# A change to a kernel

A Trainium2 kernel in raw Bass. Each change is traced through the code before it is run; then its result is given, and at the end why.

## The inputs

From the reference program:

~~~python
D_MODEL = 1024
BATCH = 1
SEQ = 256
DEPTH = 2
GRID_W = 64
CTX_LEN = 256
N_MIXERS = 3
NORM_EPS = 1e-6
CHUNK = 64
GLA_HEADS = 4
GLA_KEY = D_MODEL // 2
GLA_VAL = D_MODEL
GLA_DK = GLA_KEY // GLA_HEADS
GLA_DV = GLA_VAL // GLA_HEADS
GLA_RANK = 16
GLA_GATE_NORM = 16.0
GLA_IN = 2 * GLA_KEY + 2 * GLA_VAL + 2 * GLA_RANK
RW_HEAD = 64
RW_HEADS = D_MODEL // RW_HEAD
RW_DECAY_LORA = 64
RW_A_LORA = 64
RW_G_LORA = 160
RW_GN_EPS = 64e-5
MB_INNER = 2 * D_MODEL
MB_HEADDIM = 64
MB_HEADS = MB_INNER // MB_HEADDIM
MB_GROUPS = 4
MB_HPG = MB_HEADS // MB_GROUPS
MB_STATE = 128
MB_BC = MB_GROUPS * MB_STATE
MB_CONV_W = 5
MB_CONV_CH = MB_INNER + 2 * MB_BC
MB_IN = 2 * MB_INNER + 2 * MB_BC + 2 * MB_HEADS
D_FF = 2816
N_EXPERTS = 8
TOP_K = 2
D_FF_EXPERT = 3584
N_GLA = len(range(0, DEPTH, N_MIXERS))
N_RWKV = len(range(1, DEPTH, N_MIXERS))
N_MAMBA = len(range(2, DEPTH, N_MIXERS))
N_DENSE = len(range(0, DEPTH, 2))
N_MOE = len(range(1, DEPTH, 2))
~~~

The reference program's inputs, by name, type and shape:

~~~text
x: float32 [1, 256, 1024]
c: float32 [1, 1024]
ctx: float32 [1, 256, 1024]
c_ctx: float32 [1024]
mod_w: float32 [2, 1024, 6144]
mod_b: float32 [2, 6144]
norm_g: float32 [2, 4, 1024]
gla_w_in: float32 [1, 1024, 3104]
gla_w_g2: float32 [1, 2, 16, 512]
gla_b_g: float32 [1, 2, 512]
gla_norm_g: float32 [1, 256]
gla_w_out: float32 [1, 1024, 1024]
rw_mu: float32 [1, 6, 1024]
rw_w_rkv: float32 [1, 3, 1024, 1024]
rw_w_o: float32 [1, 1024, 1024]
rw_w0: float32 [1, 2, 1024]
rw_w1: float32 [1, 2, 1024, 64]
rw_w2: float32 [1, 2, 64, 1024]
rw_a0: float32 [1, 2, 1024]
rw_a1: float32 [1, 2, 1024, 64]
rw_a2: float32 [1, 2, 64, 1024]
rw_g1: float32 [1, 1024, 160]
rw_g2: float32 [1, 160, 1024]
rw_k_k: float32 [1, 1024]
rw_k_a: float32 [1, 1024]
rw_r_k: float32 [1, 16, 64]
rw_ln_g: float32 [1, 1024]
rw_ln_b: float32 [1, 1024]
mb_w_in: float32 [0, 1024, 5184]
mb_conv_w: float32 [0, 5, 3072]
mb_conv_b: float32 [0, 3072]
mb_dt_bias: float32 [0, 2, 32]
mb_a_log: float32 [0, 2, 32]
mb_d: float32 [0, 32]
mb_norm_g: float32 [0, 2048]
mb_w_out: float32 [0, 2048, 1024]
ff_w_gu: float32 [1, 1024, 5632]
ff_w_d: float32 [1, 2816, 1024]
moe_router: float32 [1, 1024, 8]
moe_w_gu: float32 [1, 8, 1024, 7168]
moe_w_d: float32 [1, 8, 3584, 1024]
~~~

## The kernel

This version passes the check below. Parts that the changes do not touch are left out, as marked.

~~~python
import concourse.bass as bass
from concourse import mybir
from contextlib import ExitStack
import numpy as np
F32 = mybir.dt.float32
ALU = mybir.AluOpType
ACT = mybir.ActivationFunctionType
AX = mybir.AxisListType
P = 128
D = 1024
KT = D // P
SEG = 256
TOK = 2 * SEG
CH = 64
NCH = TOK // CH
EPS = 1e-6
GH, GDK, GDV, GRANK = 4, 128, 256, 16
GKEY, GVAL = GH * GDK, GH * GDV
DFF = 2816
FT = DFF // P
RING = 6
SLOT = 2048
PACKS = [[("mod_b", 96), ("c", 8), ("c_ctx", 8), ("gla_b_g", 8), ("gla_norm_g", 2)],
         [("norm_g", 64), ("rw_mu", 48), ("rw_w0", 16)],
         [("rw_a0", 16), ("rw_k_k", 8), ("rw_k_a", 8), ("rw_r_k", 8), ("rw_ln_g", 8), ("rw_ln_b", 8)]]
VEC = {}
# ... lines 27 to 29 left out
        VEC[_name] = _n * P + _row
        _row += _rows
HP = D // P
SC = SEG // CH
GW = 64
GRK = 160
DECAY = float(np.exp(-0.5))
# ... lines 37 to 42 left out
GCOLS = 896
GT_N = GCOLS // P
# ... lines 45 to 48 left out
def hybrid_backbone(nc, A, out):
    ctx = ExitStack()
    with ctx:
        def sb(name, cols):
            return ctx.enter_context(nc.sbuf_tensor(name, [P, cols], F32))
        def sem(name):
            return ctx.enter_context(nc.semaphore(name))
        X = sb("x_stream", KT * TOK)[:, :].rearrange("p (k t) -> p k t", k=KT)
        ARENA = 32000
        ring_arena = sb("ring_arena", RING * SLOT + ARENA)
        ring, arena = ring_arena[:, 0:RING * SLOT], ring_arena[:, RING * SLOT:]
        vecs = sb("vecs", 3 * P)
        mods = sb("mods", 2 * 96)
        totals = sb("totals", NCH)
        gain = sb("gain", 2 * 4 * 16)
        ident = sb("ident", P)
        ones = sb("ones", P)
# ... lines 66 to 75 stand in the diff
            n = 1
            for d in dims:
                n *= d
            assert off + n <= ARENA, (off, n)
            v = arena[:, off:off + n]
            if len(dims) == 2:
                return v.rearrange("p (a b) -> p a b", a=dims[0])
            if len(dims) == 3:
                return v.rearrange("p (a b c) -> p a b c", a=dims[0], b=dims[1])
            return v
# ... lines 86 to 90 left out
        K = at(6144, GH, TOK)
        V = at(8192, 4, GVAL)
        O1 = at(8192, KT, TOK)
        R = at(12288, KT, TOK)
        GL = at(16384, TOK)
        LA = at(16896, GH, TOK)
# ... lines 97 to 104 left out
        ST = at(20480, 2, GDV)
# ... lines 106 to 113 left out
        KK, KEY = at(0, SC, HP, CH), at(2048, SC, HP, CH)
        AA = [at(4096 + 2048 * d, SC, HP, CH) for d in range(2)]
# ... lines 116 to 123 stand in the diff
        LW1, LA1, LG1 = at(25088, KT, P), at(26112, KT, P), at(27136, KT, GRK)
        LW2, LA2 = at(28416, D), at(29440, D)
        G1 = at(30464, SEG)
        G2 = masks2[0:GRK - P, 0:SEG]
        LM = [[at(30720 + 64 * (2 * m + q), CH) for q in range(2)] for m in range(6)]
# ... lines 129 to 152 stand in the diff
        HTM = at(4096, 2, D)
# ... lines 154 to 163 left out
        SS, MEAN_SQ, FIN_STD, FIN_RSTD = at(15552, 2, 2), at(15560, 2), at(15568, 2), at(15576, 2)
# ... lines 165 to 180 left out
        S = {n: sem(n) for n in (
# ... lines 182 to 184 left out
            "pj pj_out gla_prep_v gla_prep_s kd_t kd_t_out "
# ... lines 186 to 192 stand in the diff
            c = 96 * layer + 2 * (8 * j + k) + (1 - sg)
# ... lines 194 to 200 left out
        def second_items(eng, item):
            eng.wait_ge(S["route"], 1)
            with eng.Fori(0, MORE_ITEMS) as x:
                over = eng.value_load(more_i[0:1, bass.ds(x, 1)], min_val=0, max_val=1)
                with eng.If(over > 0):
                    item(eng.value_load(more_i[0:1, bass.ds(x + MORE_ITEMS, 1)], min_val=0, max_val=MORE_PARTS - 1), x + NE)
# ... lines 207 to 212 stand in the diff
            return slice(SEG * sg, SEG * sg + SEG)
# ... lines 214 to 221 stand in the diff
        N_SMALL = 2
# ... lines 223 to 225 left out
        chunks, frees, first = [], [], {}
# ... lines 227 to 253 left out
        PJ1 = [49, 49 + 50]
        PROJ_END = [49 + 50, 49 + 50 + 60]
        KEY_PJ = [p + 34 for p in PJ1]
        MIX_DONE = [PJ1[sg] + n for sg, ns in enumerate(((1, 18, 42, 50), (1, 18, 42, 50, 58, 60))) for n in ns]
        for sg in range(2):
# ... lines 259 to 275 stand in the diff
            def value(self, lat, i, name):
                n = len(self.steps[lat])
# ... lines 278 to 284 stand in the diff
            return v.rearrange("p (k n) -> p k n", k=k)
# ... lines 286 to 289 left out
        def _(sp):
            for n, name in enumerate(("ctx", "x")):
                sp.dma_start(x_tm[:, 2 * n:2 * n + 2, :],
                             A[name][0].rearrange("(t p) d -> p t d", p=P)).then_inc(S["x_in"], 16)
# ... lines 294 to 303 left out
            for cid, src in enumerate(chunks):
# ... lines 305 to 310 left out
                kk, cc = src.shape[1], src.shape[2]
                dst = ring[:, (cid % RING) * SLOT:(cid % RING) * SLOT + kk * cc].rearrange("p (k n) -> p k n", k=kk)
# ... lines 313 to 346 left out
        def _(pool):
            g = nc.gpsimd
            n = [0]
            def link(ins):
                n[0] += 1
                ins.then_inc(S["p_chain"], 1)
                pool.wait_ge(S["p_chain"], n[0])
# ... lines 354 to 375 left out
            for q in range(2):
                rows = slice(CH * q, CH * q + CH)
                def select(v, op, base, mult, pattern):
                    g.affine_select(out=v[rows], in_=v[rows], compare_op=op, fill=0.0, base=base,
                                    pattern=pattern, channel_multiplier=mult).then_inc(S["masks1"], 1)
                    count[0] += 1
# ... lines 382 to 388 stand in the diff
                    link(g.memset(HEAD_ONES[CH:P, CH:P], 1.0))
                select(STRICT[0], ALU.is_gt, 0, -1, [[1, CH]])
                select(STRICT[1], ALU.is_gt, 0, 1, [[-1, CH]])
                select(INCL[0], ALU.is_ge, 0, -1, [[1, CH]])
                select(INCL[1], ALU.is_ge, 0, 1, [[-1, CH]])
                select(EYE2, ALU.is_equal, 0, 1, [[-1, CH]])
                for m in range(6):
                    h, b, nb = 2 ** m, 2 ** (m + 1), CH // 2 ** (m + 1)
                    for w in range(2):
                        cols = LM[m][w].rearrange("p (n z) -> p n z", z=b)
                        link(g.memset(cols[rows, :, (0 if w == 0 else h):(h if w == 0 else b)], 0.0))
                        lo = h if w == 1 else 0
# ... lines 401 to 434 left out
        def _(pe):
# ... lines 436 to 540 left out
            pe.wait_ge(S["pj_out"], tile[0])
# ... lines 542 to 639 left out
            def segment(sg):
# ... lines 641 to 644 left out
                    pe.wait_ge(S["pj_out"], tile[0])
# ... lines 646 to 657 left out
                if sg:
                    project(first["rw_r1"], mix(sg), SEG, 4)
                    src = mix(sg)
                    hidden(LG1[:, :, 0:P], P, src)
# ... lines 662 to 723 stand in the diff
                pe.wait_ge(dv_s[d], DVS.before(1, SC))
            for p in range(HP):
                pe.wait_ge(S["u_ready"], p + 1)
                if p >= 2:
                    pe.wait_ge(S["b_out"], p - 1)
                T.matmul(by_chunk(ps[p % 2]), HEAD_ONES[:, :], U1[:, :, p, :], start=True, stop=True).then_inc(S["b_mm"], 1)
# ... lines 730 to 756 left out
            pe.wait_ge(S["pj_out"], tile[0])
# ... lines 758 to 859 left out
        def _(act):
            C = nc.scalar
            n_link = [0]
            def link(ins):
                n_link[0] += 1
                ins.then_inc(S["s_chain"], 1)
                act.wait_ge(S["s_chain"], n_link[0])
# ... lines 867 to 913 left out
                act.wait_ge(S["pj_out"], tile[0])
# ... lines 915 to 951 left out
            act.wait_ge(S["pj_out"], tile[0])
# ... lines 953 to 970 left out
            def norm_root(sg, p):
                act.wait_ge(S["kn_max"], HP * sg + p + 1)
                q = slice((p % 2) * TOK, (p % 2) * TOK + SEG)
                C.activation(ntmp[:, q], ntmp[:, q], ACT.Sqrt).then_inc(S["kn_sqrt"], 1)
            def segment(sg):
# ... lines 976 to 978 left out
                for hid, func, base, dst in ((WL, ACT.Tanh, "rw_w0", SG), (AL, ACT.Copy, "rw_a0", AA)):
                    empty(hid[:, :], func, width=SEG)
                    for d in range(2):
# ... lines 982 to 987 stand in the diff
                    if p >= 2:
                        act.wait_ge(S["kn_mm"], HP * sg + p - 1)
                    col = VEC["rw_k_k"] + p
                    C.activation(sq[:, (p % 2) * TOK:(p % 2) * TOK + SEG], ps[n % 6][:, 0:SEG], ACT.Square,
                                 scale=vecs[:, col:col + 1]).then_inc(S["k_sq"], 1)
# ... lines 993 to 999 left out
                if sg:
                    for p in range(HP):
                        empty(pairs(RR, p), width=SEG)
                    empty(G1[:, :], ACT.Sigmoid, width=SEG)
# ... lines 1004 to 1045 stand in the diff
                    act.wait_ge(dv_s[d], DVS.before(sg, SC))
            for p in range(HP):
                act.wait_ge(S["mean_sub"], p + 1)
                if p >= 2:
                    act.wait_ge(S["var_mm"], p - 1)
                C.activation(sq[:, (p % 2) * TOK:(p % 2) * TOK + SEG], pairs(YY, p), ACT.Square).then_inc(S["var_sq"], 1)
                act.wait_ge(S["var_mm"], p + 1)
# ... lines 1053 to 1057 left out
            act.wait_ge(S["pj_out"], tile[0])
# ... lines 1059 to 1105 left out
        def _(dve):
            Vv = nc.vector
            n_link = [0]
            def link(ins):
                n_link[0] += 1
                ins.then_inc(S["v_chain"], 1)
                dve.wait_ge(S["v_chain"], n_link[0])
# ... lines 1113 to 1291 left out
            def segment(sg):
# ... lines 1293 to 1295 left out
                for j in (1, 4, 2, 3, 0, 5)[:4 + 2 * sg]:
# ... lines 1297 to 1300 left out
                    for k in range(KT):
                        col = VEC["rw_mu"] + KT * j + k
# ... lines 1303 to 1310 stand in the diff
                for p in range(HP + 1):
                    if p < HP:
                        q = slice((p % 2) * TOK, (p % 2) * TOK + SEG)
                        dve.wait_ge(S["kn_mm"], HP * sg + p + 1)
                        if p >= 2:
                            dve.wait_ge(S["kn_rcp"], HP * sg + p - 1)
                        Vv.tensor_scalar(ntmp[:, q], ps[6 + p % 2][:, 0:SEG], 1e-24, None, ALU.max).then_inc(S["kn_max"], 1)
                    if p >= 1:
                        o = p - 1
                        q = slice((o % 2) * TOK, (o % 2) * TOK + SEG)
                        dve.wait_ge(S["kn_sqrt"], HP * sg + o + 1)
                        dve.wait_ge(S["kn_done"], HP * sg + o)
                        Vv.reciprocal(rstd[:, 0:SEG], ntmp[:, q]).then_inc(S["kn_rcp"], 1)
                        dve.wait_ge(S["kn_rcp"], HP * sg + o + 1)
                        dve.wait_ge(S["pj_out"], KEY_PJ[sg] + o + 1)
                        col = VEC["rw_k_k"] + o
# ... lines 1327 to 1447 stand in the diff
                dve.wait_ge(S["b_mm"], p + 1)
                Vv.tensor_tensor(VT[:, :, p, :], VT[:, :, p, :], bank3(p % 2), ALU.mult).then_inc(S["b_out"], 1)
            for p in range(HP):
                dve.wait_ge(S["mean_mm"], p + 1)
                Vv.scalar_tensor_tensor(YY[:, :, p, :], bank3(2 + p % 2), -1.0 / CH, YY[:, :, p, :],
                                        ALU.mult, ALU.add).then_inc(S["mean_sub"], 1)
# ... lines 1454 to 1457 left out
                Vv.tensor_tensor(y, y, rstd[:, 0:SEG].rearrange("p (c t) -> p c t", c=SC), ALU.mult).then_inc(S["yn"], 1)
# ... lines 1459 to 1464 left out
                Vv.tensor_tensor(y, y, bank3(6 + p % 2), ALU.mult).then_inc(S["o_in"], 1)
# ... lines 1466 to 1589 left out
~~~

## The check

Each version is built for the chip and then run in the instruction-level simulator with its race detector on. The run must end, and the outputs must be finite and agree with the reference within bounds. A version can fail by a data race, a semaphore race, a deadlock, NaN or inf, wrong values, a read of memory that it has not written, or a refusal by the build. The simulator fills memory that was never written with NaN and refuses most reads of bytes that still belong to an earlier tile.

## Change 1, to the kernel above

~~~diff
--- before.py
+++ after.py
@@ -66,10 +66,10 @@
         chunk_reset = sb("chunk_reset", TOK)
         masks2 = sb("masks2", 2 * P)
         mask_fwd, mask_bwd = masks2[:, 0:P], masks2[:, P:2 * P]
-        sq = sb("sq", 2 * TOK)
+        sqn = sb("sq_ntmp", 4 * TOK)
+        sq, ntmp = sqn[:, 0:2 * TOK], sqn[:, 2 * TOK:4 * TOK]
         std = sb("std", TOK)
         rstd = sb("rstd", TOK)
-        ntmp = sb("ntmp", 2 * TOK)
         banks = ctx.enter_context(nc.psum_tensor("banks", [P, 8 * 512], F32))
         ps = [banks[:, 512 * i:512 * i + 512] for i in range(8)]
         def at(off, *dims):
@@ -116,8 +116,10 @@
         SG = [at(8192 + 2048 * d, SC, HP, CH) for d in range(2)]
         VT = at(12288, SC, HP, CH)
         RR = at(14336, SC, HP, CH)
-        YY = at(16384, SC, HP, CH)
+        YY = at(22528, SC, HP, CH)
         XX = at(16384, KT, SEG)
+        KD = [at(16384, SC, HP, CH), KEY]
+        KD_TMP = at(18432, SC, HP, CH)
         HS = at(18432, KT, SEG)
         XJ = [at(20480 + 2048 * n, KT, SEG) for n in range(2)]
         WL, AL = at(24576, SEG), at(24832, SEG)
@@ -129,24 +131,27 @@
         STRICT = [at(30720 + 64 * (12 + q), CH) for q in range(2)]
         INCL = [at(30720 + 64 * (14 + q), CH) for q in range(2)]
         EYE2 = at(30720 + 64 * 16, CH)
+        EYES = EYE2.unsqueeze(1).to_broadcast([P, HP, CH])
         HEAD_ONES = at(31808, P)
-        PC = [at(31936 + 8 * d, HP) for d in range(2)]
-        KAM = at(31952, HP)
+        KAM = at(31968, HP)
         def by_pair(v):
             return v.rearrange("p (a b) -> p a b", a=HP)
-        scan_tiles = [by_pair(arena[:, 18432 + 512 * n:18432 + 512 * n + 512]) for n in range(22)]
+        scan_tiles = [by_pair(arena[:, 18432 + 512 * n:18432 + 512 * n + 512]) for n in range(22) if not 8 <= n < 12]
         scan_tiles += [by_pair(ring[:, 512 * n:512 * n + 512]) for n in range(RING * SLOT // 512)]
-        scan_tiles += [by_pair(v[:, 512 * n:512 * n + 512]) for v in (sq, ntmp) for n in range(2)]
+        def double(n):
+            return ring[:, 512 * n:512 * n + 1024].rearrange("p (a b) -> p a b", a=HP)
         WORK = []
-        SCAN_NAMES = ("B", "K", "T", "TT", "X", "A0", "A1", "R", "Bt", "Kt", "Vt", "Lak", "Mrb", "Mrk", "W", "SA",
-                      "NT1", "NT2", "NT3", "NT4", "NT5", "t", "kka")
+        ring_tiles, arena_tiles = scan_tiles[18:], scan_tiles[:18]
+        RING_NAMES = ("S", "SL", "TT6", "S5")
+        ARENA_NAMES = ("Bt0", "Bt1", "Kt", "Lak", "Mrb", "Mrk", "W", "SA", "R")
         for d in range(2):
-            WORK.append(dict(zip(SCAN_NAMES, scan_tiles[d::2])))
-            WORK[d]["sum"] = by_pair((std, rstd)[d][:, :])
-            WORK[d]["e2"] = WORK[d]["sum"]
-            WORK[d]["e3"] = X[:, :, CH * (2 + d):CH * (2 + d) + CH]
+            WORK.append({name: double(8 * d + 2 * n) for n, name in enumerate(("AI0", "AI1", "Z0", "ZT"))})
+            WORK[d].update(zip(RING_NAMES, ring_tiles[16 + d::2]))
+            WORK[d].update(zip(ARENA_NAMES, arena_tiles[d::2]))
             WORK[d]["ST"] = X[:, :, CH * d:CH * d + CH]
-        U1 = at(4096, SC, HP, CH)
+        V_TOK = [by_pair(std[:, :]), by_pair(rstd[:, :])] + [X[:, :, CH * (2 + n):CH * (2 + n) + CH] for n in range(2)]
+        U1 = sqn[:, :].rearrange("p (c a b) -> p c a b", c=SC, a=HP)
+        E3 = [at(25088, SC, HP, CH), at(28416, SC, HP, CH)]
         GW2A, GW2B = at(18432, D), at(19456, D)
         O3 = at(20480, KT, SEG)
         H3 = at(2048, KT, SEG)
@@ -186,7 +191,7 @@
             "att att_out att_m sup snew sinter y_out fn_sq fn_ss fn_std fn_done "
             "ff_sil ff_hid ffd ffd_out "
             "rw_small mix_ready k_sq kn_mm kn_max kn_sqrt kn_rcp kn_done masks1 "
-            "st_zero u_ready b_mm b_out mean_mm mean_sub var_sq var_mm var_std yn gate_mm o_in "
+            "sums e3 e2 keys_b ident_a ident_z vt vt_out st_zero u_ready b_mm b_out mean_mm mean_sub var_sq var_mm var_std yn gate_mm o_in "
             "h_tm h_tm_out rt_in logits ex_in ex_out sel pos route pg xg xg_out sil hh pwt pwt_out yd_out sc sc_out res_t res_out gain_diag gain_mm gain_out fin_ss fin_ms fin_std gu_used wd_used "
             "v_chain s_chain p_chain out_t out_c stored").split()}
         def mod(layer, j, k, sg):
@@ -207,6 +212,12 @@
             return eng.value_load(more_i[0:1, 2 * MORE_ITEMS:2 * MORE_ITEMS + 1], min_val=NE, max_val=NE + MORE_ITEMS)
         def two_banks(b):
             return banks[:, 512 * b:512 * b + 1024].rearrange("p (a b) -> p a b", a=HP)
+        def scan_banks(d, half):
+            return two_banks(4 * d + 2 * half)
+        def pick(v, d, g):
+            return v[:, g % SC if d == 0 else SC - 1 - g % SC, :, :]
+        def flat4(v):
+            return v[:, :, :, :].rearrange("p c a b -> p (c a b)")
         def by_chunk(bank):
             return bank[:, 0:SEG].rearrange("p (c t) -> p c t", c=SC)
         def tok_cols(sg):
@@ -214,8 +225,12 @@
         pe_s = [sem(f"scan_pe{d}") for d in range(2)]
         dv_s = [sem(f"scan_dve{d}") for d in range(2)]
         ac_s = [sem(f"scan_act{d}") for d in range(2)]
-        pre_v = [sem(f"pre_dve{d}") for d in range(2)]
-        pre_s = [sem(f"pre_act{d}") for d in range(2)]
+        fr_s = [sem(f"scan_front{d}") for d in range(2)]
+        lv_s = [sem(f"level_pe{d}") for d in range(2)]
+        zv_s = [sem(f"level_dve{d}") for d in range(2)]
+        za_s = [sem(f"level_act{d}") for d in range(2)]
+        raw_pe = [sem(f"scan_raw_pe{d}") for d in range(2)]
+        bt_act = [sem(f"scan_bt_act{d}") for d in range(2)]
         w_in = [sem(f"w_in{i}") for i in range(RING)]
         gu_in = [sem(f"gu_in{i}") for i in range(GU_RING)]
         wd_in = [sem(f"wd_in{i}") for i in range(WD_RING)]
@@ -259,17 +274,15 @@
             for n, name in ((1, "k"), (2, "v"), (0, "r"))[:2 + sg]:
                 stream(f"rw_{name}{sg}", cols256(rkv[n], 4), "pj", PJ1[sg] + 34 + 8 * "kvr".index(name), 2)
         stream("rw_o", cols256(A["rw_w_o"][0], 4), "pj", PROJ_END[1], 2)
-        levels = range(1, 6)
-        PE_STEPS, DV_STEPS, AC_STEPS = [], [], []
+        PE_STEPS, DV_STEPS, AC_STEPS, FR_STEPS = [], [], [], []
         for lat in range(2):
-            PE_STEPS.append(["Vt", "NT", "Lak"] + ["Mrb", "Mrk"] * lat + ["Bt", "Kt", "T0"]
-                            + [x for l in levels for x in [f"X{l}"] + [f"TX{l}"] * (l < 5) + [f"TXT{l}"]]
-                            + ["W", "SA"] + ["y"] * lat + ["U"])
-            DV_STEPS.append(["kka", "B"] + ["R"] * lat + ["PC", "t1", "t2", "t3", "K", "TT0", "TT", "NT1", "Lak"]
-                            + ["Mrb", "Mrk"] * lat
-                            + ["NT2", "NT3", "NT4", "NT5"] + [x for l in levels for x in [f"T{l}"] * (l < 5) + [f"TT{l}"]]
-                            + ["y"] * lat + ["U", "ST"])
-            AC_STEPS.append(["Vt", "Bt", "Kt", "T0"] + [f"X{l}" for l in levels] + ["W", "SA"])
+            PE_STEPS.append(["PK"] + ["Mrb"] * lat + ["LakV", "W"] + ["Mrk"] * lat + ["SA"] + ["y0", "y"] * lat + ["U"])
+            DV_STEPS.append(["Lak"] + ["Mrb", "Mrk", "y"] * lat + ["U", "ST"])
+            AC_STEPS.append(["Kt", "W", "SA"])
+            FR_STEPS.append(["A0", "A"] + ["R"] * lat)
+        LV_STEPS = [[f"L{l}" for l in range(6)]] * 2
+        ZV_STEPS = [["Z0a", "Z0b"] + [f"{x}{l}" for l in range(5) for x in "St"] + ["S5a", "S5b"]] * 2
+        ZA_STEPS = [[f"C{l}" for l in range(6)]] * 2
         class Steps:
             def __init__(self, steps, sems):
                 self.steps, self.sems = steps, sems
@@ -278,7 +291,8 @@
                 return SC * len(self.steps[0]) * lat + i * n + self.steps[lat].index(name) + 1
             def before(self, lat, i):
                 return SC * len(self.steps[0]) * lat + i * len(self.steps[lat])
-        PES, DVS, ACS = Steps(PE_STEPS, pe_s), Steps(DV_STEPS, dv_s), Steps(AC_STEPS, ac_s)
+        PES, DVS, ACS, FRS = Steps(PE_STEPS, pe_s), Steps(DV_STEPS, dv_s), Steps(AC_STEPS, ac_s), Steps(FR_STEPS, fr_s)
+        LVS, ZVS, ZAS = Steps(LV_STEPS, lv_s), Steps(ZV_STEPS, zv_s), Steps(ZA_STEPS, za_s)
         all_scanned = SC * (len(PE_STEPS[0]) + len(PE_STEPS[1]))
         def slot(cid, k):
             v = ring[:, (cid % RING) * SLOT:(cid % RING + 1) * SLOT]
@@ -382,7 +396,9 @@
                     pool.wait_ge(S["masks1"], count[0])
                 if q == 0:
                     count = [0]
-                    for v in [x for m in LM for x in m] + STRICT + INCL + [EYE2]:
+                    for v in [x for m in LM for x in m]:
+                        link(g.memset(v, -1.0))
+                    for v in STRICT + INCL + [EYE2]:
                         link(g.memset(v, 1.0))
                     link(g.memset(HEAD_ONES[:, :], 0.0))
                     link(g.memset(HEAD_ONES[0:CH, 0:CH], 1.0))
@@ -662,62 +678,106 @@
                     hidden(LG1[:, :, P:GRK], GRK - P, src)
                 pe.wait_ge(S["pj_out"], tile[0])
                 pe.wait_ge(S["kn_done"], HP * (sg + 1))
+            rows = [slice(0, CH), slice(CH, P)]
+            def heads(d, half, lhs, rhs, cross, first=True, last=True):
+                bank = scan_banks(d, half)
+                for p in range(HP):
+                    for r in range(2):
+                        x = rhs[rows[r], p, :]
+                        ins = T.matmul(bank[rows[1 - r if cross and p >= HP // 2 else r], p, 0:x.shape[-1]],
+                                       lhs[rows[r], p, :], x, start=first and p % (HP // 2) == 0, stop=last,
+                                       skip_group_check=True)
+                return ins
+            def raw(d, g):
+                pe.wait_ge(fr_s[d], FRS.value(g // SC, g % SC, "A"))
+                heads(d, 0, pick(AA[d], d, g), WORK[d][f"AI{g % 2}"], True).then_inc(raw_pe[d], 1)
+            def level(d, lat, i, l):
+                w = WORK[d]
+                if l == 0:
+                    pe.wait_ge(zv_s[d], ZVS.value(lat, i, "t0"))
+                    pe.wait_ge(bt_act[d], SC * lat + i + 1)
+                    heads(d, 0, w["SL"], w["Z0"], True).then_inc(lv_s[d], 1)
+                elif l < 5:
+                    pe.wait_ge(zv_s[d], ZVS.value(lat, i, f"t{l}"))
+                    pe.wait_ge(za_s[d], ZAS.value(lat, i, f"C{l - 1}"))
+                    heads(d, 0, w["SL"], w["ZT"], True).then_inc(lv_s[d], 1)
+                else:
+                    pe.wait_ge(zv_s[d], ZVS.value(lat, i, "S5b"))
+                    pe.wait_ge(za_s[d], ZAS.value(lat, i, "C4"))
+                    pe.wait_ge(ac_s[d], ACS.value(lat, i, "W"))
+                    if lat:
+                        pe.wait_ge(dv_s[d], DVS.value(lat, i, "Mrk"))
+                    heads(d, 1, w["S5"], w["ZT"][:, :, CH:2 * CH], True).then_inc(lv_s[d], 1)
             def scan(lat, i):
-                bank = [ps[4 * d:4 * d + 4] for d in range(2)]
-                rows = [slice(0, CH), slice(CH, P)]
-                both = range(2)
                 w = WORK
-                def heads(d, b, terms, need):
-                    for c, n in need:
-                        pe.wait_ge(c.sems[d], c.value(lat, i, n))
-                    for p in range(HP):
-                        for q, (lhs, rhs) in enumerate(terms):
-                            for r in rows:
-                                ins = T.matmul(bank[d][b][r, p * CH:p * CH + CH], lhs[r, p, :],
-                                               EYE2[r, :] if rhs is None else rhs[r, p, :],
-                                               start=(q == 0), stop=(q == len(terms) - 1))
-                    ins.then_inc(pe_s[d], 1)
-                A = [w[d][f"A{i % 2}"] for d in both]
-                for d in both:
-                    heads(d, 3, [(VT[:, i if d == 0 else SC - 1 - i], None)], [])
-                for d in both:
-                    heads(d, 0, [(w[d]["B"], A[d])], [(DVS, "B")])
-                    heads(d, 1, [(w[d]["K"], A[d])], [(DVS, "K")])
+                g = SC * lat + i
+                AI = [w[d][f"AI{g % 2}"] for d in range(2)]
+                KX = [pick(KD[d], d, g) for d in range(2)]
+                V = [V_TOK[i], V_TOK[SC - 1 - i]]
+                def levels(l):
+                    for d in range(2):
+                        level(d, lat, i, l)
+                levels(0)
+                for d in range(2):
+                    pe.wait_ge(dv_s[d], DVS.before(lat, i))
+                    heads(d, 1, KX[d], AI[d], True).then_inc(pe_s[d], 1)
+                levels(1)
+                if i < 2:
+                    for d in range(2):
+                        pe.wait_ge(dv_s[d], DVS.value(lat, i, "Lak"))
+                        heads(d, 1, VT[:, i if d == 0 else SC - 1 - i], EYES, True).then_inc(S["vt"], 1)
                 if lat:
-                    for d in both:
-                        heads(d, 2, [(w[d]["B"], w[d]["R"])], [])
-                        heads(d, 3, [(w[d]["K"], w[d]["R"])], [(ACS, "Vt")])
-                for d in both:
-                    heads(d, 1, [(w[d]["B"], None)], [(DVS, "Lak")])
-                    heads(d, 2, [(w[d]["K"], None)], [(DVS, "Mrb")] if lat else [])
-                for d in both:
-                    heads(d, 3, [(w[d]["TT"], None)], [(DVS, "Mrk")] if lat else [(DVS, "TT"), (ACS, "Vt")])
-                for l in levels:
-                    for d in both:
-                        if l == 1:
-                            heads(d, 0, [(w[d]["NT1"], w[d]["T"])], [(DVS, "NT5"), (ACS, "T0")])
-                        else:
-                            heads(d, 0, [(w[d][f"NT{l}"], w[d]["T"])], [(DVS, f"T{l - 1}")])
-                    for d in both:
-                        if l < 5:
-                            heads(d, 1, [(w[d]["TT"], w[d]["X"])], [(ACS, f"X{l}")] + ([(DVS, f"TT{l - 1}")] if l > 1 else []))
-                            heads(d, 2, [(w[d]["X"], w[d]["TT"])], [])
-                        else:
-                            heads(d, 2, [(w[d]["X"], w[d]["TT"])], [(ACS, "X5"), (DVS, "TT4")])
-                for d in both:
-                    pe.wait_ge(dv_s[d], DVS.before(lat, i))
-                    heads(d, 3, [(A[d], w[d]["ST"]), (w[d]["Lak"], w[d]["Vt"])], [])
-                for d in both:
-                    heads(d, 0, [(w[d]["TT"], w[d]["W"])], [(ACS, "W"), (DVS, "TT5")])
-                for d in both:
+                    for d in range(2):
+                        pe.wait_ge(dv_s[d], DVS.value(lat, i, "Lak"))
+                        if i < 2:
+                            pe.wait_ge(S["vt_out"], 4 + 2 * i + d + 1)
+                        pe.wait_ge(fr_s[d], FRS.value(lat, i, "R"))
+                        heads(d, 1, pick(AA[d], d, g), w[d]["R"], True).then_inc(pe_s[d], 1)
+                levels(2)
+                pe.wait_ge(S["vt_out"], 4 * lat + 2 * min(i, 1) + 2)
+                for d in range(2):
+                    pe.wait_ge(dv_s[d], DVS.value(lat, i, "Mrb" if lat else "Lak"))
+                    heads(d, 1, w[d]["Lak"], V[d], False, last=False).then_inc(pe_s[d], 1)
+                levels(3)
+                for d in range(2):
+                    pe.wait_ge(pe_s[d], PES.value(lat, i, "LakV"))
+                    heads(d, 1, AI[d][:, :, 0:CH], w[d]["ST"], True, first=False).then_inc(pe_s[d], 1)
+                levels(4)
+                if lat:
+                    for d in range(2):
+                        pe.wait_ge(ac_s[d], ACS.value(lat, i, "W"))
+                        heads(d, 1, KX[d], w[d]["R"], True).then_inc(pe_s[d], 1)
+                levels(5)
+                if i < SC - 1:
+                    for d in range(2):
+                        raw(d, g + 1)
+                for d in range(2):
+                    pe.wait_ge(za_s[d], ZAS.value(lat, i, "C5"))
+                    heads(d, 1, w[d]["TT6"], w[d]["W"], False).then_inc(pe_s[d], 1)
+                if lat:
+                    for d in range(2):
+                        pe.wait_ge(ac_s[d], ACS.value(lat, i, "SA"))
+                        heads(d, 1, w[d]["ST"], w[d]["R"], False, last=False).then_inc(pe_s[d], 1)
+                    for d in range(2):
+                        pe.wait_ge(pe_s[d], PES.value(lat, i, "y0"))
+                        heads(d, 1, V[d], w[d]["Mrk"], True, first=False, last=False)
+                        heads(d, 1, w[d]["SA"], w[d]["Mrb"], True, first=False).then_inc(pe_s[d], 1)
+                for d in range(2):
                     if lat:
-                        heads(d, 1, [(w[d]["ST"], w[d]["R"]), (w[d]["SA"], w[d]["Mrb"]), (w[d]["Vt"], w[d]["Mrk"])],
-                              [(ACS, "SA")])
-                    heads(d, 2, [(w[d]["Bt"], w[d]["SA"]), (w[d]["Kt"], w[d]["Vt"])], [(ACS, "SA")])
+                        pe.wait_ge(dv_s[d], DVS.value(lat, i, "y"))
+                    else:
+                        pe.wait_ge(ac_s[d], ACS.value(lat, i, "SA"))
+                    heads(d, 1, w[d]["Kt"], V[d], True, last=False)
+                    heads(d, 1, w[d][f"Bt{g % 2}"], w[d]["SA"], True, first=False).then_inc(pe_s[d], 1)
             for sg in range(2):
                 segment(sg)
                 if sg == 0:
                     pe.wait_ge(S["st_zero"], 2)
+                pe.wait_ge(S["keys_b"], 4 * (sg + 1))
+                pe.wait_ge(S["ident_a"], 2 * (sg + 1))
+                for d in range(2):
+                    raw(d, SC * sg)
+                pe.wait_ge(S["ident_z"], 6 * (sg + 1))
                 for i in range(SC):
                     scan(sg, i)
             for d in range(2):
@@ -982,6 +1042,12 @@
                         for p in range(HP):
                             col = VEC[base] + HP * d + p
                             empty(pairs(dst[d], p), ACT.Sigmoid, width=SEG, bias=vecs[:, col:col + 1])
+                for d in range(2):
+                    act.wait_ge(S["sums"], 2 * SC * sg + SC * (d + 1))
+                    C.activation(flat4(E3[d]), flat4(SG[d]), ACT.Exp, scale=DECAY).then_inc(S["e3"], 1)
+                for d in range(2):
+                    act.wait_ge(S["e3"], 2 * sg + d + 1)
+                    C.activation(flat4(SG[d]), flat4(SG[d]), ACT.Exp, scale=-DECAY).then_inc(S["e2"], 1)
                 for p in range(HP):
                     n = tile[0]
                     act.wait_ge(S["pj"], n + 1)
@@ -1004,42 +1070,55 @@
                     empty(G2, ACT.Sigmoid, rows=GRK - P, width=SEG)
                 act.wait_ge(S["pj_out"], tile[0])
                 act.wait_ge(S["kn_done"], HP * (sg + 1))
-            def before_scan(g):
-                for d in range(2):
-                    w = WORK[d]
-                    act.wait_ge(pre_v[d], 3 * g + 2)
-                    e1 = w[f"A{g % 2}"]
-                    C.activation(e1, e1, ACT.Exp, scale=-DECAY).then_inc(pre_s[d], 1)
-                    C.activation(w["e3"], w["sum"], ACT.Exp, scale=DECAY).then_inc(pre_s[d], 1)
-                    act.wait_ge(pre_s[d], 3 * g + 2)
-                    C.activation(w["e2"], w["sum"], ACT.Exp, scale=-DECAY).then_inc(pre_s[d], 1)
             def scan(lat, i):
-                def step(d, dst, src, func, scale, need):
-                    for c, n in need:
-                        act.wait_ge(c.sems[d], c.value(lat, i, n))
-                    C.activation(dst, src, func, scale=scale).then_inc(ac_s[d], 1)
-                def bk(d, b):
-                    return ps[4 * d + b][:, :].rearrange("p (a b) -> p a b", a=HP)
                 w = WORK
-                for d in range(2):
-                    step(d, w[d]["Vt"], bk(d, 3), ACT.Copy, 1.0, [(PES, "Vt")])
-                for d in range(2):
-                    step(d, w[d]["Bt"], bk(d, 1), ACT.Copy, 1.0, [(PES, "Bt")])
-                    step(d, w[d]["Kt"], bk(d, 2), ACT.Copy, 1.0, [(PES, "Kt")])
-                for d in range(2):
-                    step(d, w[d]["T"], bk(d, 3), ACT.Copy, 1.0, [(PES, "T0")])
-                for l in levels:
-                    for d in range(2):
-                        step(d, w[d]["X"], bk(d, 0), ACT.Copy, -1.0, [(PES, f"X{l}")])
-                    if l == 3 and i < SC - 1:
-                        before_scan(SC * lat + i + 1)
-                for d in range(2):
-                    step(d, w[d]["W"], bk(d, 3), ACT.Copy, -1.0, [(PES, "W")])
-                for d in range(2):
-                    step(d, w[d]["SA"], bk(d, 0), ACT.Copy, 1.0, [(PES, "SA")])
+                g = SC * lat + i
+                def level_out(l):
+                    for d in range(2):
+                        act.wait_ge(zv_s[d], ZVS.value(lat, i, f"S{l + 1}" if l < 4 else "S5b"))
+                        half = slice(0 if l < 4 else CH, 2 * CH)
+                        C.copy(w[d]["ZT"][:, :, half], scan_banks(d, 0)[:, :, half]).then_inc(za_s[d], 1)
+                level_out(0)
+                for d in range(2):
+                    act.wait_ge(pe_s[d], PES.value(lat, i, "PK"))
+                    C.copy(w[d]["Kt"], scan_banks(d, 1)[:, :, CH:2 * CH]).then_inc(ac_s[d], 1)
+                level_out(1)
+                if i < 2:
+                    for d in range(2):
+                        act.wait_ge(S["vt"], 4 * lat + 2 * i + d + 1)
+                        C.copy(V_TOK[i if d == 0 else SC - 1 - i], scan_banks(d, 1)[:, :, 0:CH]).then_inc(S["vt_out"], 1)
+                level_out(2)
+                level_out(3)
+                for d in range(2):
+                    act.wait_ge(pe_s[d], PES.value(lat, i, "W"))
+                    C.activation(w[d]["W"], scan_banks(d, 1)[:, :, 0:CH], ACT.Copy, scale=-1.0).then_inc(ac_s[d], 1)
+                level_out(4)
+                for d in range(2):
+                    act.wait_ge(lv_s[d], LVS.value(lat, i, "L5"))
+                    act.wait_ge(pe_s[d], PES.before(lat, i))
+                    C.activation(w[d]["TT6"], scan_banks(d, 1)[:, :, 0:CH], ACT.Copy, scale=-1.0).then_inc(za_s[d], 1)
+                if i < SC - 1:
+                    removal_turned(g + 1)
+                for d in range(2):
+                    act.wait_ge(pe_s[d], PES.value(lat, i, "SA"))
+                    C.copy(w[d]["SA"], scan_banks(d, 1)[:, :, 0:CH]).then_inc(ac_s[d], 1)
+            def removal_turned(g):
+                for d in range(2):
+                    act.wait_ge(zv_s[d], ZVS.value(g // SC, g % SC, "Z0a"))
+                    C.copy(WORK[d][f"Bt{g % 2}"], scan_banks(d, 0)[:, :, CH:2 * CH]).then_inc(bt_act[d], 1)
+            def identities():
+                for d in range(2):
+                    C.copy(WORK[d]["AI0"][:, :, CH:2 * CH], EYES).then_inc(S["ident_a"], 1)
+                for d in range(2):
+                    C.copy(WORK[d]["Z0"][:, :, CH:2 * CH], EYES).then_inc(S["ident_z"], 1)
+                for d in range(2):
+                    C.activation(WORK[d]["S5"], EYES, ACT.Copy, scale=-1.0).then_inc(S["ident_z"], 1)
+                for d in range(2):
+                    C.copy(WORK[d]["AI1"][:, :, CH:2 * CH], EYES).then_inc(S["ident_z"], 1)
             for sg in range(2):
                 segment(sg)
-                before_scan(SC * sg)
+                identities()
+                removal_turned(SC * sg)
                 for i in range(SC):
                     scan(sg, i)
                 for d in range(2):
@@ -1303,8 +1382,52 @@
                         ins = Vv.scalar_tensor_tensor(XJ[n % 2][:, k, :], XX[:, k, :], vecs[:, col:col + 1], HS[:, k, :],
                                                       ALU.mult, ALU.add)
                     ins.then_inc(S["mix_ready"], 1)
+                    if j == 2:
+                        sums(sg)
                     if j == 3:
+                        if sg == 0:
+                            rates(0)
+                            grown((KD[0], AA[0], KD_TMP, AA[1]), 0)
                         keys(sg)
+                if sg:
+                    rates(1)
+                    directions(1)
+                    link(Vv.tensor_tensor(flat4(U1), flat4(KD[0]), flat4(KD[1]), ALU.add))
+                    grown((KD[0], AA[0], KD[1], AA[1]), 1)
+                else:
+                    directions(0)
+            def sums(sg):
+                dve.wait_ge(S["pj_out"], PJ1[sg] + 17)
+                for d in range(2):
+                    for c in range(SC):
+                        v = SG[d][:, c, :, :].rearrange("p a b -> p (a b)")
+                        if d == 1:
+                            v = v[:, ::-1]
+                        Vv.tensor_tensor_scan(v, chunk_reset[:, :], v, 0.0, ALU.mult, ALU.add).then_inc(S["sums"], 1)
+            def rates(sg):
+                dve.wait_ge(S["mix_ready"], 4 + 6 * sg)
+                dve.wait_ge(S["pj_out"], KEY_PJ[sg])
+                for dst, a in ((KD[0], AA[0]), (KD_TMP, AA[1])):
+                    for p in range(HP):
+                        k = VEC["rw_k_a"] + p
+                        ins = Vv.tensor_scalar(dst[:, :, p, :], a[:, :, p, :], vecs[:, k:k + 1], KAM[:, p:p + 1], ALU.mult, ALU.add)
+                link(ins)
+            def grown(tensors, sg):
+                for n, v in enumerate(tensors):
+                    dve.wait_ge(S["e3"], 2 * sg + n // 2 + 1)
+                    ins = Vv.tensor_tensor(flat4(v), flat4(v), flat4(E3[n // 2]), ALU.mult)
+                    if sg:
+                        ins.then_inc(S["keys_b"], 1)
+                if sg == 0:
+                    link(ins)
+            def directions(sg):
+                dve.wait_ge(S["pj_out"], KEY_PJ[sg] + HP)
+                for v, by in ((KD[0], KEY), (AA[0], KK), (KEY, KD_TMP), (AA[1], KK)):
+                    ins = Vv.tensor_tensor(flat4(v), flat4(v), flat4(by), ALU.mult)
+                    if sg == 0:
+                        ins.then_inc(S["keys_b"], 1)
+                if sg:
+                    link(ins)
             def keys(sg):
                 if sg == 0:
                     link(Vv.tensor_scalar(KAM[:, :], vecs[:, VEC["rw_k_a"]:VEC["rw_k_a"] + HP], -1.0, 1.0, ALU.mult, ALU.add))
@@ -1327,121 +1450,112 @@
                         Vv.scalar_tensor_tensor(KK[:, :, o, :], KEY[:, :, o, :], vecs[:, col:col + 1],
                                                 rstd[:, 0:SEG].rearrange("p (c t) -> p c t", c=SC),
                                                 ALU.mult, ALU.mult).then_inc(S["kn_done"], 1)
-            def pick(v, d, g):
-                return v[:, g % SC if d == 0 else SC - 1 - g % SC, :, :]
-            def sums(g):
+            def over(v):
+                return v.unsqueeze(1).to_broadcast([P, HP, CH])
+            def flat2(v):
+                return v.rearrange("p a b -> p (a b)")
+            def front(d, g):
+                lat, i = g // SC, g % SC
+                ai, kk, e2 = WORK[d][f"AI{g % 2}"], pick(KK, d, g), pick(SG[d], d, g)
+                to, frm, edge = (slice(1, CH), slice(0, CH - 1), 0) if d == 0 else (slice(0, CH - 1), slice(1, CH), CH - 1)
+                Vv.tensor_copy(ai[:, :, edge:edge + 1], kk[:, :, edge:edge + 1]).then_inc(fr_s[d], 1)
+                Vv.tensor_tensor(ai[:, :, to], kk[:, :, to], e2[:, :, frm], ALU.mult).then_inc(fr_s[d], 1)
+            def reading(d, g):
+                Vv.tensor_tensor(WORK[d]["R"], pick(RR, d, g), pick(SG[d], d, g), ALU.mult).then_inc(fr_s[d], 1)
+            def level_mask(d, lat, i, l, src):
+                w = WORK[d]
+                Vv.tensor_tensor(w["S"], src, over(LM[l][d]), ALU.mult).then_inc(zv_s[d], 1)
+            def level_turn(d, lat, i, l):
+                w = WORK[d]
+                dve.wait_ge(zv_s[d], ZVS.value(lat, i, f"S{l}"))
+                Vv.transpose(flat2(w["SL"]), flat2(w["S"])).then_inc(zv_s[d], 1)
+            def start(g):
+                lat, i = g // SC, g % SC
                 for d in range(2):
                     w = WORK[d]
-                    sg_c = pick(SG[d], d, g).rearrange("p a b -> p (a b)")
-                    run = w["sum"].rearrange("p a b -> p (a b)")
-                    if d == 1:
-                        sg_c, run = sg_c[:, ::-1], run[:, ::-1]
-                    Vv.tensor_tensor_scan(run, chunk_reset[:, :], sg_c, 0.0, ALU.mult, ALU.add).then_inc(pre_v[d], 1)
-                for d in range(2):
-                    w = WORK[d]
-                    dve.wait_ge(pre_v[d], 3 * g + 1)
-                    Vv.tensor_tensor(w[f"A{g % 2}"], w["sum"], pick(SG[d], d, g), ALU.subtract).then_inc(pre_v[d], 1)
-            def removal(g):
-                for d in range(2):
-                    dve.wait_ge(pre_s[d], 3 * g + 1)
-                    e1 = WORK[d][f"A{g % 2}"]
-                    Vv.tensor_tensor(e1, pick(KK, d, g), e1, ALU.mult).then_inc(pre_v[d], 1)
+                    dve.wait_ge(raw_pe[d], g + 1)
+                    Vv.tensor_tensor(w["Z0"][:, :, 0:CH], scan_banks(d, 0)[:, :, 0:CH], over(STRICT[d]), ALU.mult).then_inc(zv_s[d], 1)
+                    dve.wait_ge(zv_s[d], ZVS.value(lat, i, "Z0a"))
+                    Vv.tensor_tensor(w["Z0"][:, :, 0:CH], w["Z0"][:, :, 0:CH], EYES, ALU.add).then_inc(zv_s[d], 1)
+                    dve.wait_ge(zv_s[d], ZVS.value(lat, i, "Z0b"))
+                    level_mask(d, lat, i, 0, w["Z0"][:, :, 0:CH])
+                    level_turn(d, lat, i, 0)
             def scan(lat, i):
                 w = WORK
-                def bk(d, b):
-                    return ps[4 * d + b][:, :].rearrange("p (a b) -> p a b", a=HP)
-                def over(v):
-                    return v.unsqueeze(1).to_broadcast([P, HP, CH])
-                def vec(v):
-                    return v.unsqueeze(2).to_broadcast([P, HP, CH])
-                def need(d, *what):
-                    for c, n in what:
-                        dve.wait_ge(c.sems[d], c.value(lat, i, n))
-                    dve.wait_ge(dv_s[d], DVS.before(lat, i) + said[d])
-                def said_one(d):
-                    said[d] += 1
-                said = [0, 0]
-                def mult(d, dst, a, b, *what):
-                    need(d, *what)
-                    Vv.tensor_tensor(dst, a, b, ALU.mult).then_inc(dv_s[d], 1)
-                    said_one(d)
-                def add(d, dst, a, b, *what):
-                    need(d, *what)
-                    Vv.tensor_tensor(dst, a, b, ALU.add).then_inc(dv_s[d], 1)
-                    said_one(d)
-                ka = vecs[:, VEC["rw_k_a"]:VEC["rw_k_a"] + HP]
-                for d in range(2):
-                    dve.wait_ge(pe_s[d], PES.before(lat, i))
-                for d in range(2):
-                    dve.wait_ge(pre_v[d], 3 * (SC * lat + i) + 3)
-                    mult(d, w[d]["kka"], pick(KK, d, i), pick(AA[d], d, i))
-                    dve.wait_ge(pre_s[d], 3 * (SC * lat + i) + 3)
-                    mult(d, w[d]["B"], w[d]["kka"], w[d]["e3"])
-                    if lat:
-                        mult(d, w[d]["R"], pick(RR, d, i), w[d]["e2"])
-                    need(d)
-                    Vv.tensor_copy(PC[d], w[d]["e2"][:, :, CH - 1 if d == 0 else 0]).then_inc(dv_s[d], 1)
-                    said_one(d)
-                for d in range(2):
-                    mult(d, w[d]["t"], pick(AA[d], d, i), vec(ka))
-                    add(d, w[d]["t"], w[d]["t"], vec(KAM))
-                    mult(d, w[d]["t"], w[d]["t"], pick(KEY, d, i))
-                    mult(d, w[d]["K"], w[d]["t"], w[d]["e3"])
-                for d in range(2):
-                    mult(d, w[d]["TT"], bk(d, 0), over(LM[0][d]), (PES, "NT"))
-                    need(d)
-                    Vv.tensor_tensor(w[d]["TT"], over(EYE2), w[d]["TT"], ALU.subtract).then_inc(dv_s[d], 1)
-                    said_one(d)
-                    mult(d, w[d]["NT1"], bk(d, 0), over(LM[1][d]))
-                    mult(d, w[d]["Lak"], bk(d, 1), over(STRICT[d]), (PES, "Lak"))
+                g = SC * lat + i
+                def masked(d, name, mask):
+                    dve.wait_ge(pe_s[d], PES.value(lat, i, "PK" if name == "Lak" else name))
+                    Vv.tensor_tensor(w[d][name], scan_banks(d, 1)[:, :, 0:CH], over(mask), ALU.mult).then_inc(dv_s[d], 1)
+                for l in range(1, 5):
+                    for d in range(2):
+                        dve.wait_ge(lv_s[d], LVS.value(lat, i, f"L{l - 1}"))
+                        level_mask(d, lat, i, l, scan_banks(d, 0)[:, :, 0:CH])
+                    for d in range(2):
+                        level_turn(d, lat, i, l)
+                    if l == 1:
+                        for d in range(2):
+                            dve.wait_ge(ac_s[d], ACS.value(lat, i, "Kt"))
+                            masked(d, "Lak", STRICT[d])
+                    if l == 2:
+                        if lat:
+                            for d in range(2):
+                                masked(d, "Mrb", INCL[d])
+                    if l == 3 and i < SC - 1:
+                        for d in range(2):
+                            front(d, g + 1)
+                for d in range(2):
+                    dve.wait_ge(lv_s[d], LVS.value(lat, i, "L4"))
+                    lo, hi = slice(0, CH // 2), slice(CH // 2, CH)
+                    for r in range(2):
+                        at_rows = [slice(CH * r, CH * r + CH // 2), slice(CH * r + CH // 2, CH * r + CH)]
+                        Vv.transpose(w[d]["S5"][at_rows[1 - d], :, (lo, hi)[d]],
+                                     scan_banks(d, 0)[at_rows[d], :, (hi, lo)[d]]).then_inc(zv_s[d], 1)
                 if lat:
                     for d in range(2):
-                        mult(d, w[d]["Mrb"], bk(d, 2), over(INCL[d]), (PES, "Mrb"))
-                        mult(d, w[d]["Mrk"], bk(d, 3), over(INCL[d]), (PES, "Mrk"))
-                for l in levels:
-                    if l == 1:
-                        for n in range(2, 6):
-                            for d in range(2):
-                                mult(d, w[d][f"NT{n}"], bk(d, 0), over(LM[n][d]))
-                    for d in range(2):
-                        if l < 5:
-                            add(d, w[d]["T"], w[d]["T"], bk(d, 1), (PES, f"TX{l}"))
-                        add(d, w[d]["TT"], w[d]["TT"], bk(d, 2), (PES, f"TXT{l}"))
-                    if l == 2 and i < SC - 1:
-                        sums(SC * lat + i + 1)
-                    if l == 3 and i < SC - 1:
-                        removal(SC * lat + i + 1)
-                for d in range(2):
-                    if lat:
-                        add(d, pick(YY, d, i), pick(YY, d, i), bk(d, 1), (PES, "y"))
-                    add(d, w[d]["ST"], w[d]["ST"], bk(d, 2), (PES, "U"))
-                    mult(d, w[d]["ST"], w[d]["ST"], vec(PC[d]), (DVS, "U"))
+                        masked(d, "Mrk", INCL[d])
+                if i < SC - 1:
+                    start(g + 1)
+                if lat:
+                    for d in range(2):
+                        dve.wait_ge(pe_s[d], PES.value(lat, i, "y"))
+                        y = pick(YY, d, i)
+                        Vv.tensor_tensor(y, y, scan_banks(d, 1)[:, :, 0:CH], ALU.add).then_inc(dv_s[d], 1)
+                        if i < SC - 1:
+                            reading(d, g + 1)
+                for d in range(2):
+                    st = w[d]["ST"]
+                    dve.wait_ge(pe_s[d], PES.value(lat, i, "U"))
+                    Vv.tensor_tensor(st, st, scan_banks(d, 1)[:, :, 0:CH], ALU.add).then_inc(dv_s[d], 1)
+                    last = CH - 1 if d == 0 else 0
+                    dve.wait_ge(dv_s[d], DVS.value(lat, i, "U"))
+                    Vv.tensor_tensor(st, st, pick(SG[d], d, g)[:, :, last:last + 1].to_broadcast([P, HP, CH]), ALU.mult).then_inc(dv_s[d], 1)
             for sg in range(2):
                 segment(sg)
-                dve.wait_ge(S["mix_ready"], 4 + 6 * sg)
                 if sg == 0:
                     for d in range(2):
                         Vv.memset(WORK[d]["ST"], 0.0).then_inc(S["st_zero"], 1)
+                        for l in range(5):
+                            ins = Vv.tensor_tensor(LM[l][d], LM[l][d], EYE2, ALU.add)
+                    link(ins)
                     dve.wait_ge(S["st_zero"], 2)
-                else:
-                    link(Vv.memset(YY[:, :, :, :], 0.0))
                 dve.wait_ge(S["pj_out"], PROJ_END[sg])
                 dve.wait_ge(S["kn_done"], HP * (sg + 1))
-                sums(SC * sg)
-                removal(SC * sg)
+                dve.wait_ge(S["e2"], 2 * (sg + 1))
+                for d in range(2):
+                    front(d, SC * sg)
+                    if sg:
+                        reading(d, SC * sg)
+                if sg:
+                    for p in range(HP):
+                        u, k = U1[:, :, p, :], VEC["rw_r_k"] + p
+                        Vv.scalar_tensor_tensor(u, u, vecs[:, k:k + 1], RR[:, :, p, :], ALU.mult, ALU.mult).then_inc(S["u_ready"], 1)
+                start(SC * sg)
+                if sg:
+                    link(Vv.memset(YY[:, :, :, :], 0.0))
                 for i in range(SC):
                     scan(sg, i)
             for d in range(2):
                 dve.wait_ge(dv_s[d], DVS.before(1, SC))
-            link(Vv.scalar_tensor_tensor(U1[:, :, :, :].rearrange("p c a b -> p (c a b)"),
-                                         AA[0][:, :, :, :].rearrange("p c a b -> p (c a b)"), -2.0,
-                                         AA[1][:, :, :, :].rearrange("p c a b -> p (c a b)"), ALU.add, ALU.add))
-            for p in range(HP):
-                u, k = U1[:, :, p, :], VEC["rw_k_a"] + p
-                link(Vv.tensor_scalar(u, u, vecs[:, k:k + 1], 2.0, ALU.mult, ALU.add))
-                link(Vv.tensor_tensor(u, u, KEY[:, :, p, :], ALU.mult))
-                k = VEC["rw_r_k"] + p
-                Vv.scalar_tensor_tensor(u, u, vecs[:, k:k + 1], RR[:, :, p, :], ALU.mult, ALU.mult).then_inc(S["u_ready"], 1)
             def bank3(b):
                 return ps[b][:, 0:SEG].rearrange("p (c t) -> p c t", c=SC)
             for p in range(HP):
~~~

### Trace

1. The hunks in order.
 - `sq` and `ntmp` become halves of one tensor `sqn`.
 - `YY` moves to 22528, `KD[0]` takes 16384 (also `XX`), and `KD_TMP` takes 18432 (also `HS`).
 - `PC` goes and `KAM` moves to 31968.
 - Scan tiles skip n = 8..11. `WORK` is rebuilt with wide tiles in the ring. `V_TOK` uses `std`, `rstd` and X columns 128..255. `U1` moves to `sqn`, and `E3` sits at 25088 and 28416.
 - Semaphores `sums e3 e2 keys_b ident_a ident_z vt vt_out` and seven pairs of scan semaphores are added. `pre_v` and `pre_s` go.
 - Step lists are rewritten. Masks `LM` start at -1.
 - PE: `heads` with crossed output rows, two banks per half. ACT: `E3` and in-place exponentials, evacuations, identities. DVE: `sums`, `rates`, `grown`, `directions`, `front`, `start`, and a new scan.

2. Addresses. `scan_tiles` n = 0..7 cover 18432..22528 and n = 12..21 cover 24576..29696. `YY` holds 22528..24576, exactly the skipped n = 8..11. Nine arena names times two directions use all 18 arena tiles. In the ring, `double` reaches float 512*14+1024 = 8192, and `ring_tiles[16 + d::2]` starts at 512*16 = 8192 and uses eight tiles up to 12288 = RING*SLOT. No overlap inside the working set.

3. `E3[0]` is 25088..27136, which is `LW1` and `LA1`; `E3[1]` is 28416..30464, which is `LW2` and `LA2`. Does ACT overwrite weights still being read? The E3 loop follows the `for hid, ...` loop, which empties all 34 lora tiles, so PE has finished with them for that segment. Segment 1 needs them again; the old tiles n = 13..21 already covered most of these bytes, but the reload's wait lies in lines left out.

4. Head placement in `heads`. Call N the layout with head r on rows r, and S the one where p >= 4 is swapped. `raw` reads N and N and writes S, so `Z0` and `Bt` are S. Levels 0 to 5 write N, S, N, S, N, S, so `S5` and `ZT` at level 5 are both N and `TT6` is S. `PK` gives S for `Lak` and `Kt`; `VT` against `EYES` gives S for `V_TOK`. `LakV` (S, uncrossed) and `W` (N, crossed) both land in S. `SA` is S, and `U` returns N, matching `ST`. `y0` is N, and the two crossed products add in N. Layouts agree.

5. Row tiles in one PSUM bank. In an uncrossed group, or in either bank of a crossed one, the two row tiles write different 64-row halves. Accumulation that changes the row tile in bank p >= 4 is fenced: `pe.wait_ge(pe_s[d], PES.value(lat, i, "LakV"))` before `W`, and the `y0` wait before the crossed y terms. `start` is set only at p = 0 and p = 4, one clear per bank and half, which fits the Trainium skill's PSUM page on `first_mm` clearing a whole bank over the written quadrants.

6. The reuse of half 1, first trip of lat 1 (i = 0): `PK` waits for DVE before(1,0). `vt` waits `Lak`, which itself waits `Kt`. `Mrb` waits `vt_out` at 4+0+d+1. `LakV` waits `vt_out` 6. `Mrk` waits ACT `W`; `L5` waits `Mrk`. `SA` waits `C5`, `y0` waits `SA`, and `U` waits `y`. At i = 2 the wait is 4+2+2 = 8, and four increments per segment give 8. These close.

7. Transposes. `level_turn` transposes 32x32 blocks only, as the skill's vector page says. Levels 0..4 have masks of block size at most 32, so the nonzero parts are inside diagonal blocks. Level 5 moves one 32x32 off-diagonal block between quadrants, per half; d = 0 takes rows lo, columns hi, into rows hi, columns lo, the right transposed place.

8. DVE preparation, segment 0. The j loop is 1, 4, 2, 3. At j = 2, `sums(0)` waits `pj_out` PJ1+17. At j = 3 the order is `rates(0)`, `grown(...)`, then `keys(sg)`. `rates` waits `mix_ready` and `pj_out` at KEY_PJ, and both can be met.

9. What does `rates(0)` read? `Vv.tensor_scalar(dst[:, :, p, :], a[:, :, p, :], vecs[:, k:k + 1], KAM[:, p:p + 1], ALU.mult, ALU.add)`. `AA` is emptied by tile 34, and `vecs` is an input pack. Who writes `KAM`? The printed writer is in `keys`: `if sg == 0: link(Vv.tensor_scalar(KAM[:, :], ...))`. `keys(0)` is called after `rates(0)` returns. DVE issues in program order, so all sixteen `tensor_scalar` instructions of `rates(0)` are issued before the write. Before the change `KAM` was read only in `scan`, after `keys`, so the old order was right.

10. Could the bytes 31968..31976 hold the right values anyway? `HEAD_ONES` ends at 31936 and the masks end before 31808, so no printed persistent object writes there. `KAM` lies in the last 32 floats of the arena. Whether layer 0 ever touched these bytes is in lines left out; 1 - k_a would not be there in any case. Memory that was never written holds NaN. A wrong value read there enters `KD[0]` and `KD_TMP`, then KD times `E3`, then `KEY`, `Lak`, `Kt`, `U` and `ST`, and `ST` carries it into segment 1 and on to the outputs.

11. Another place: `directions(0)` follows `keys(0)` at once, and `AA[0]` times `KK` reads `KK[:, :, 7, :]`. In `keys` the last wait is for `kn_done` at 7, never 8, and `pj_out` does not cover it. One other DVE instruction stands between. The vector page reports that one intervening operation removed the stale read, but gives the semaphore as the guarantee, so this is a possible same-engine race, met after step 9.

12. `U1` in `sqn`: it is written after `keys(1)`, which has waited for all `kn_mm`, so PE has finished reading `sq`, and for `kn_rcp` after each DVE read of `ntmp`. `YY` is cleared after `PROJ_END`, when PE has finished with `XJ[1]`. Both close. `rates(1)` reads a valid `KAM`, written in segment 0.

13. Ranking. The read of `KAM` before its only printed write is certain on every schedule and comes first. If the bytes are untouched, they hold NaN; if layer 0 left data there, the result is wrong values. The missing `kn_done` wait is later and only possible. The forecast is a failure by NaN, from never-written bytes.

Verdict before the run: it produces NaN or inf (chance of passing: 5 in 100).

### Result

The version failed with a data race.

~~~text
RaceCondition: Single-core race (core 0)
READ(ring_arena) without proper synchronization with prior op WRITE(ring_arena) which is DVE instruction #345, but this READ is only synchronized with DVE instructions through #344.
Prior Instruction I-13123 : DVE TensorScalarPtr wait:S[pj_out]>=91 out=[dt.float32@ring_arena_set+12736:[[44288, 128], [512, 4], [1, 64]]] in=[dt.float32@ring_arena_set+14784:[[44288, 128], [512, 4], [1, 64]], dt.float32@vecs_set+279:[[384, 128], [1, 1]], dt.float32@rstd_set:[[512, 128], [1, 256]]] op0=AluOpType.mult reverse0=False op1=AluOpType.mult reverse1=False apply_transpose=False is_tensor_scalar_addr=False is_scalar_tensor_tensor=True is_tensor_tensor_scan=False negate_second_output=False  update:S[kn_done]++1
Current Instruction I-13126 : DVE TensorTensor out=[dt.float32@ring_arena_set+16384:[[44288, 128], [1, 2048]]] in=[dt.float32@ring_arena_set+16384:[[44288, 128], [1, 2048]], dt.float32@ring_arena_set+12288:[[44288, 128], [1, 2048]]] op=AluOpType.mult  update:S[keys_b]++1
~~~

## Trying a fix

Step 11 found it: I-13123 writes `KK` tile 7 (12736 = 12288 + 448); I-13126, `directions(0)`, reads it without awaiting `kn_done` 8. A wait there cures it. `KEY`'s overwrite likewise follows an unawaited read, and step 9's `KAM` must be written before `rates(0)`.

~~~diff
--- before.py
+++ after.py
@@ -1387,4 +1387,5 @@
                     if j == 3:
                         if sg == 0:
+                            link(Vv.tensor_scalar(KAM[:, :], vecs[:, VEC["rw_k_a"]:VEC["rw_k_a"] + HP], -1.0, 1.0, ALU.mult, ALU.add))
                             rates(0)
                             grown((KD[0], AA[0], KD_TMP, AA[1]), 0)
@@ -1423,13 +1424,13 @@
             def directions(sg):
                 dve.wait_ge(S["pj_out"], KEY_PJ[sg] + HP)
-                for v, by in ((KD[0], KEY), (AA[0], KK), (KEY, KD_TMP), (AA[1], KK)):
+                dve.wait_ge(S["kn_done"], HP * (sg + 1))
+                for n, (v, by) in enumerate(((KD[0], KEY), (AA[0], KK), (KEY, KD_TMP), (AA[1], KK))):
                     ins = Vv.tensor_tensor(flat4(v), flat4(v), flat4(by), ALU.mult)
                     if sg == 0:
                         ins.then_inc(S["keys_b"], 1)
-                if sg:
-                    link(ins)
+                        dve.wait_ge(S["keys_b"], n + 1)
+                    else:
+                        link(ins)
             def keys(sg):
-                if sg == 0:
-                    link(Vv.tensor_scalar(KAM[:, :], vecs[:, VEC["rw_k_a"]:VEC["rw_k_a"] + HP], -1.0, 1.0, ALU.mult, ALU.add))
                 for p in range(HP + 1):
                     if p < HP:
~~~

`kn_done` reaches 8 and 16 through writes issued before `directions`, so the new wait can be met and covers every `KK` tile. `keys_b` still counts 4 per segment, and the waits on it follow their own increments. `KAM` is complete before `rates(0)`. No space is added. The race stopped the run before the scan, so a later race or wrong values there may still show; left-out reload waits for the weights under `E3` are the main doubt. Chance of passing: 60 in 100.

The patched version failed with a data race.

~~~text
RaceCondition: Single-core race (core 0)
WRITE(ring_arena) without proper synchronization with prior op READ(ring_arena) which is DVE instruction #639, but this WRITE is only synchronized with DVE instructions through #635.
Prior Instruction I-13654 : DVE TensorTensor wait:S[e3]>=4 out=[dt.float32@ring_arena_set+18432:[[44288, 128], [1, 2048]]] in=[dt.float32@ring_arena_set+18432:[[44288, 128], [1, 2048]], dt.float32@ring_arena_set+40704:[[44288, 128], [1, 2048]]] op=AluOpType.mult  update:S[keys_b]++1
Current Instruction I-13660 : DVE TensorTensor out=[dt.float32@ring_arena_set+40960:[[44288, 128], [1, 512]]] in=[dt.float32@ring_arena_set+26624:[[44288, 128], [1, 512]], dt.float32@ring_arena_set+20480:[[44288, 128], [1, 512]]] op=AluOpType.mult  update:S[scan_front0]++1
~~~

### A second try, on top of the first

The `KK` race is gone; a fault it hid now shows in segment 1. I-13654 is the last product of `grown(1)`: `AA[1]` (18432 = 12288 + 6144) times `E3[1]` (40704 = 12288 + 28416). I-13660 is `reading(0, 4)`, writing `R` of direction 0: tile n = 20, at 28672, hence 40960. `E3[1]` runs to 42752, so both `R` tiles lie in it. `grown(1)` only increments `keys_b`; its four products are #636 to #639, and DVE has synchronized through #635, the linked `U1` sum. The change's placing of `E3` over `R`, with no wait in `grown(1)`, set this off. DVE must await `keys_b` 8 before `reading`. At the end of `grown(1)` the wait also covers `Mrb` and `Mrk`, which DVE writes partly over `E3[0]`.

~~~diff
--- before.py
+++ after.py
@@ -1422,4 +1422,6 @@
                 if sg == 0:
                     link(ins)
+                else:
+                    dve.wait_ge(S["keys_b"], 8)
             def directions(sg):
                 dve.wait_ge(S["pj_out"], KEY_PJ[sg] + HP)
~~~

`directions(0)` gives four increments of `keys_b` and `grown(1)` four more, all issued by DVE before the wait, so 8 is reached and no deadlock arises. Every `E3` read is then complete before `R`, `Mrb` or `Mrk` is written. Segment 0 ran its scan under the detector, which supports the shared steps. The y steps of segment 1, their PSUM groups and the left-out readers after the scan remain untried and may hide another fault. Chance of passing: 70 in 100.

The patched version passed the check.

The pass bears out both races. The wait on `keys_b` 8 cures the second. The patched version was not run on a chip. No run tested the `KAM` move alone. `KEY`'s overwrite in `directions`, the third product, follows the first product, which reads `KEY`. The first try's wait after the second product covers that read, so not every one of its waits there is needed.

## Why change 1 failed

The check's messages show its rule: issue order on one DVE does not order a read after a write, nor a write after a read. A completion that DVE has waited for, itself or through another engine, does.

Before the change the scan's first read of `KK` came after the full `kn_done` wait. `R` shared no bytes with the exponentials, since `e3` lay in `X`, and `need` waited for all earlier steps of its own direction of the scan.

For a chip, the skill's vector page says a same-engine read after write needs a semaphore, yet measured that one intervening DVE operation removed the stale read. `KD[0]` times `KEY` intervenes, so harm from the first pair is unsettled and not run. The second pair is a write after a read, with the two operations of `front` between; no run shows that a chip would meet harm there either, so the last patch is known only to satisfy the check.

The trace in hindsight. Step 11 found the exact pair, but step 13 ranked it as "later and only possible". It took a measurement about one intervening operation as a reason for doubt, where the check asks for a completion wait. With `kn_done` waited to 7 and eight writes issued, the failure could be counted from the printed code, whatever the timing.

Steps 9 and 10 are right that `rates(0)` reads `KAM` before `keys(0)` writes it, and the patched version moves that write. Step 10's further claim, that NaN follows, rests on the bytes being unwritten; no run reported that read. Step 13 assumed that it would be reported before the race. The race was reported, although the `KAM` read is issued earlier.

Step 2's "No overlap inside the working set" left `E3` out. `R` (28672..29696) lies on `E3[1]`, which `grown` reads in segment 1 shortly before `reading` writes `R`. The run after the first try reported this as a race.

Step 1 counts seven added pairs of scan semaphores. The diff adds six: `fr_s`, `lv_s`, `zv_s`, `za_s`, `raw_pe` and `bt_act`.

To carry over. When a change adds a DVE read of bytes that earlier DVE instructions write, find the last DVE instruction whose completion some wait before the read covers, itself or through another engine. If that instruction comes before the last write to those bytes, and no explicit drain stands between that write and the read, treat the pair as a race under this check, even with another DVE operation in between. Do the same for a DVE write over bytes that earlier DVE instructions read, and include each new tile in the overlap count.
